# Query-weight staging moved to strided loads, earlier key preparation for the short sequence, and the order of the final normalisation

A Trainium2 kernel in Tile, reviewed for correctness before it was run.

## The reference

~~~python
import math
import jax, jax.numpy as jnp
from jax import lax
import numpy as np
D_MODEL = 1024
BATCH = 1
SEQ = 1024
DEPTH = 1
DEC_BATCH = 1
DEC_SEQ = 512
PAST_LEN = 128
MIX_WIDTH = D_MODEL
MLA_HEADS = 8
QK_NOPE = 64
QK_ROPE = 32
V_HEAD = 64
MLA_WIDTH = MLA_HEADS * V_HEAD
Q_LORA = 256
KV_LORA = 256
FNET_GROUPS = 4
FNET_WIDTH = MIX_WIDTH - MLA_WIDTH
FNET_GROUP_DIM = FNET_WIDTH // FNET_GROUPS
IN_COLS = Q_LORA + KV_LORA + QK_ROPE + FNET_WIDTH
D_FF = 2816
CONV_W = 3
ROPE_THETA = 10000.0
RMS_EPS = 1e-6
Q_BLOCK = 128
ATTN_SCALE = 1.0 / math.sqrt(QK_NOPE + QK_ROPE)
kernel_name = "hybrid_mla_fnet_convffn_encoder"
def rmsnorm(x, g):
    xf = x.astype(jnp.float32)
    out = xf * lax.rsqrt(jnp.mean(xf * xf, axis=-1, keepdims=True) + RMS_EPS)
    return (out * g.astype(jnp.float32)).astype(x.dtype)
def rope_tables(seq_len):
    pos = jnp.arange(seq_len, dtype=jnp.float32)
    inv_freq = ROPE_THETA ** (-jnp.arange(0, QK_ROPE, 2, dtype=jnp.float32) / QK_ROPE)
    ang = pos[:, None] * inv_freq[None, :]
    return jnp.cos(ang), jnp.sin(ang)
def apply_rope(x, cos, sin):
    xf = x.astype(jnp.float32)
    x1, x2 = jnp.split(xf, 2, axis=-1)
    out = jnp.concatenate([x1 * cos - x2 * sin, x2 * cos + x1 * sin], axis=-1)
    return out.astype(x.dtype)
def mla(c_q, c_kv, k_rope_raw, g_q, w_uq, g_kv, w_ukv):
    b, s, _ = c_q.shape
    cos, sin = rope_tables(s)
    q = (rmsnorm(c_q, g_q) @ w_uq).reshape(b, s, MLA_HEADS, QK_NOPE + QK_ROPE)
    q_nope = q[..., :QK_NOPE]
    q_rope = apply_rope(q[..., QK_NOPE:], cos[None, :, None, :], sin[None, :, None, :])
    kv = (rmsnorm(c_kv, g_kv) @ w_ukv).reshape(b, s, MLA_HEADS, QK_NOPE + V_HEAD)
    k_nope = kv[..., :QK_NOPE]
    v = kv[..., QK_NOPE:]
    k_rope = apply_rope(k_rope_raw, cos[None], sin[None])
    nb = s // Q_BLOCK
    qn_blk = q_nope.reshape(b, nb, Q_BLOCK, MLA_HEADS, QK_NOPE).transpose(1, 0, 2, 3, 4)
    qr_blk = q_rope.reshape(b, nb, Q_BLOCK, MLA_HEADS, QK_ROPE).transpose(1, 0, 2, 3, 4)
    def block(args):
        qn, qr = args
        scores = (jnp.einsum('bqhd,bkhd->bhqk', qn, k_nope, preferred_element_type=jnp.float32)
                  + jnp.einsum('bqhr,bkr->bhqk', qr, k_rope, preferred_element_type=jnp.float32)) * ATTN_SCALE
        probs = jax.nn.softmax(scores, axis=-1).astype(v.dtype)
        return jnp.einsum('bhqk,bkhd->bqhd', probs, v)
    out = lax.map(block, (qn_blk, qr_blk))
    return out.transpose(1, 0, 2, 3, 4).reshape(b, s, MLA_WIDTH)
def fourier_mix(u, w_fnet):
    b, s, _ = u.shape
    ug = u.reshape(b, s, FNET_GROUPS, FNET_GROUP_DIM).astype(jnp.float32)
    fr = jnp.fft.fftn(ug, axes=(1, 3), norm="ortho").real.astype(u.dtype)
    out = jnp.einsum('bsgc,gcd->bsgd', fr, w_fnet)
    return out.reshape(b, s, FNET_WIDTH)
def dwconv_centred(h, w, bias):
    s = h.shape[1]
    half = CONV_W // 2
    hp = jnp.pad(h, ((0, 0), (half, half), (0, 0)))
    out = bias
    for j in range(CONV_W):
        out = out + hp[:, j:j + s, :] * w[j]
    return out
def conv_ffn(h, w_gate, w_up, conv_w, conv_b, w_down):
    gate = dwconv_centred(h @ w_gate, conv_w, conv_b)
    act = jax.nn.gelu(gate, approximate=True) * (h @ w_up)
    return act @ w_down
def trunk(x, g_pre_mix, w_in, g_q, w_uq, g_kv, w_ukv, w_fnet, w_out, g_post_mix,
          g_pre_ffn, w_gate, w_up, conv_w, conv_b, w_down, g_post_ffn):
    for l in range(DEPTH):
        h = rmsnorm(x, g_pre_mix[l])
        p = h @ w_in[l]
        c_q = p[..., :Q_LORA]
        c_kv = p[..., Q_LORA:Q_LORA + KV_LORA]
        k_rope = p[..., Q_LORA + KV_LORA:Q_LORA + KV_LORA + QK_ROPE]
        f_in = p[..., Q_LORA + KV_LORA + QK_ROPE:]
        a = mla(c_q, c_kv, k_rope, g_q[l], w_uq[l], g_kv[l], w_ukv[l])
        f = fourier_mix(f_in, w_fnet[l])
        mix = jnp.concatenate([a, f], axis=-1) @ w_out[l]
        x = x + rmsnorm(mix, g_post_mix[l])
        h = rmsnorm(x, g_pre_ffn[l])
        x = x + rmsnorm(conv_ffn(h, w_gate[l], w_up[l], conv_w[l], conv_b[l], w_down[l]), g_post_ffn[l])
    return x
def setup_inputs(seed: int = 0) -> dict:
    key = jax.random.key(seed)
    ks = jax.random.split(key, 20)
    f32 = jnp.float32
    def nrm(k, shape, fan_in):
        return jax.random.normal(k, shape, f32) * (fan_in ** -0.5)
    def gain(k, dim):
        return 1.0 + 0.02 * jax.random.normal(k, (DEPTH, dim), f32)
    return {
        "x_prompt": jax.random.normal(ks[0], (BATCH, SEQ, D_MODEL), f32),
        "x_sample": jax.random.normal(ks[1], (DEC_BATCH, DEC_SEQ, D_MODEL), f32),
        "g_pre_mix": gain(ks[2], D_MODEL),
        "w_in": nrm(ks[3], (DEPTH, D_MODEL, IN_COLS), D_MODEL),
        "g_q": gain(ks[4], Q_LORA),
        "w_uq": nrm(ks[5], (DEPTH, Q_LORA, MLA_HEADS * (QK_NOPE + QK_ROPE)), Q_LORA),
        "g_kv": gain(ks[6], KV_LORA),
        "w_ukv": nrm(ks[7], (DEPTH, KV_LORA, MLA_HEADS * (QK_NOPE + V_HEAD)), KV_LORA),
        "w_fnet": nrm(ks[8], (DEPTH, FNET_GROUPS, FNET_GROUP_DIM, FNET_GROUP_DIM), FNET_GROUP_DIM),
        "w_out": nrm(ks[9], (DEPTH, MIX_WIDTH, D_MODEL), MIX_WIDTH),
        "g_post_mix": gain(ks[10], D_MODEL),
        "g_pre_ffn": gain(ks[11], D_MODEL),
        "w_gate": nrm(ks[12], (DEPTH, D_MODEL, D_FF), D_MODEL),
        "w_up": nrm(ks[13], (DEPTH, D_MODEL, D_FF), D_MODEL),
        "conv_w": nrm(ks[14], (DEPTH, CONV_W, D_FF), CONV_W),
        "conv_b": 0.01 * jax.random.normal(ks[15], (DEPTH, D_FF), f32),
        "w_down": nrm(ks[16], (DEPTH, D_FF, D_MODEL), D_FF),
        "g_post_ffn": gain(ks[17], D_MODEL),
    }
def reference(x_prompt, x_sample, g_pre_mix, w_in, g_q, w_uq, g_kv, w_ukv, w_fnet, w_out,
              g_post_mix, g_pre_ffn, w_gate, w_up, conv_w, conv_b, w_down, g_post_ffn):
    y_prompt = trunk(x_prompt, g_pre_mix, w_in, g_q, w_uq, g_kv, w_ukv, w_fnet, w_out, g_post_mix,
                     g_pre_ffn, w_gate, w_up, conv_w, conv_b, w_down, g_post_ffn)
    y_sample = trunk(x_sample, g_pre_mix, w_in, g_q, w_uq, g_kv, w_ukv, w_fnet, w_out, g_post_mix,
                     g_pre_ffn, w_gate, w_up, conv_w, conv_b, w_down, g_post_ffn)
    return (y_prompt, y_sample)
_drawn_inputs = setup_inputs
def setup_inputs(seed=0):
    import zlib
    import numpy as np
    out = dict(_drawn_inputs(seed))
    spreads = {}
    factors = {'g_pre_mix': 3.33,
     'g_q': 8.0,
     'g_kv': 8.0,
     'g_post_mix': 3.536,
     'g_pre_ffn': 3.388,
     'conv_b': 22.834,
     'g_post_ffn': 17.762}
    for name, (base, spread) in spreads.items():
        noise = np.random.default_rng([zlib.crc32(name.encode()), seed]).standard_normal(out[name].shape)
        drawn = base * np.exp(spread * noise) if base else spread * noise
        out[name] = __import__('jax').numpy.asarray(drawn.astype(out[name].dtype))
    for name, factor in factors.items():
        out[name] = (out[name] * factor).astype(out[name].dtype)
    return out
~~~

## The kernel before

This version passed the check below.

Parts that the change does not touch are left out, as marked.

~~~python
import math
from contextlib import ExitStack
import concourse.bass as bass
import concourse.tile as tile
from concourse import mybir
from concourse.masks import make_identity
from concourse._compat import with_exitstack
F32 = mybir.dt.float32
F32R = mybir.dt.float32r
AF = mybir.ActivationFunctionType
ALU = mybir.AluOpType
AX = mybir.AxisListType
PSUM = bass.MemoryType.PSUM
DRAM = bass.MemoryType.DRAM
P = 128
D = 1024
KT = D // P
S_LONG = 1024
S_SHORT = 512
HEADS = 8
NOPE = 64
ROPE = 32
LORA = 256
GROUPS = 4
D_FF = 2816
NJ = D_FF // P
EPS = 1e-6
ORDER = (7, 0, 1, 2, 3, 4, 5, 6)
ATTN_SCALE = 1.0 / math.sqrt(NOPE + ROPE)
NPG = 51
# ... lines 31 to 35 left out
def kernel_body(
    ctx: ExitStack,
    tc: tile.TileContext,
    x_prompt, x_sample, g_pre_mix, w_in, g_q, w_uq, g_kv, w_ukv, w_fnet, w_out,
    g_post_mix, g_pre_ffn, w_gate, w_up, conv_w, conv_b, w_down, g_post_ffn,
    t_rope, t_sel, t_dft, t_dft_l, t_dft_s,
    y_prompt, y_sample,
):
    nc = tc.nc
    w_in, w_uq, w_ukv, w_fnet, w_out = w_in[0], w_uq[0], w_ukv[0], w_fnet[0], w_out[0]
    w_gate, w_up, conv_w, w_down = w_gate[0], w_up[0], conv_w[0], w_down[0]
    sb = ctx.enter_context(tc.tile_pool(name="sb", bufs=1))
    psp = ctx.enter_context(tc.tile_pool(name="psp", bufs=1, space=PSUM))
    dr = ctx.enter_context(tc.tile_pool(name="dr", bufs=1, space=DRAM))
# ... lines 50 to 53 left out
    def pg(shape, dt, base):
        return sb.tile(shape, dt, tag="pg", bufs=NPG, name=nm(base))
    def small(base, n=1, bufs=8):
        return sb.tile([P, n], F32, tag=f"sm_{base}", bufs=bufs, name=nm(base))
    def ps1(base):
        return psp.tile([P, 512], F32, tag="ps", bufs=4, name=nm(base))
    def ps2(base):
        return psp.tile([P, 1024], F32, tag="ps2", bufs=2, name=nm(base))
    def f32(ap):
        return ap.bitcast(F32)
    mm = nc.tensor.matmul
    def load(dst, src):
        nc.sync.dma_start(dst, src)
    def store(dst, src):
        nc.sync.dma_start(dst, src)
    pending = [[], []]
    def store_later(dst, src):
        pending[1].append((dst, src))
    def flush(keep=0):
        pending[0] += pending[1][:0 if keep else len(pending[1])]
        for dst, src in pending[0]:
            store(dst, src)
        pending[:] = [pending[1] if keep else [], []]
    def split(hi, lo, src, lo_eng=None):
        nc.scalar.copy(hi, src)
        (lo_eng or nc.gpsimd).tensor_tensor(out=lo, in0=src, in1=f32(hi), op=ALU.subtract)
    ident = sb.tile([P, P], F32, name="ident")
    make_identity(nc, ident)
    sel = sb.tile([P, P], F32, name="sel")
    mhalf = sb.tile([P, 2], F32, name="mhalf")
    nc.vector.memset(mhalf, -0.5)
    mone = sb.tile([P, 1], F32, name="mone")
    nc.vector.memset(mone, -1.0)
    par = sb.tile([P, P], F32, name="par")
    first_row = {}
    def load_params(col, entries):
        rows = pg([P, P], F32, "parr")
        row = 0
        for keys, ap, n in entries:
            load(rows[row:row + n, :], ap.rearrange("(k p) -> k p", p=P))
            step = n // len(keys)
            for i, key in enumerate(keys):
# ... lines 96 to 102 left out
    def param(key, i):
        c = first_row[key] + i
        return par[:, c:c + 1]
    def rstd(ss, n, cols=1):
        v = small("v", cols)
        nc.vector.tensor_scalar(out=v, in0=ss, scalar1=1.0 / n, scalar2=EPS, op0=ALU.mult, op1=ALU.add)
# ... lines 109 to 119 left out
    def seq(x, y, S, tdft, name):
# ... lines 121 to 124 left out
        q.mixT = dr.tile([D, S], F32, name=f"mixT_{name}")
        q.x1 = dr.tile([S, D], F32, name=f"x1_{name}")
# ... lines 127 to 132 left out
    def load_x(q, c, blocks=range(4)):
        xs = []
        for b in blocks:
            t0 = c * 512 + b * P
            xb = pg([P, D], F32, "xb")
            load(xb, q.x[t0:t0 + P, :])
            xs.append(xb)
        return xs
    def norm_x(xs):
        for xb in xs:
            junk = pg([P, D], F32, "junk")
            ss = small("ss")
            nc.scalar.activation(junk, xb, AF.Square, accum_out=ss)
            r = rstd(ss, D)
            nc.vector.tensor_scalar(out=xb, in0=xb, scalar1=r, scalar2=None, op0=ALU.mult)
    def prep_win(w, k, raw, eng):
        hi = pg([P, 1024], F32R, "winh")
        lo = pg([P, 1024], F32R, "winl")
        split(hi, lo, raw, eng)
        w.t.append((hi, lo))
    def load_win(k):
        raw = pg([P, 1024], F32, "winr")
        load(raw[:, 0:512], w_in[k * P:(k + 1) * P, 0:512])
        load(raw[:, 512:1024], w_in[k * P:(k + 1) * P, 544:1056])
        return raw
    def prep_win_kr(w):
        krr = pg([P, KT, 32], F32, "krr")
        load(krr, w_in[:, 512:544].rearrange("(k p) c -> p k c", p=P))
        w.kr = pg([P, KT, P], F32R, "krw")
        nc.scalar.copy(w.kr[:, :, 0:32], krr)
# ... lines 163 to 190 left out
    def in_finish(q, c, b, o, cb):
# ... lines 192 to 196 left out
        for i in range(2):
            hs = slice(i * LORA, (i + 1) * LORA)
            nc.scalar.activation(cn[:, hs], pc[:, hs], AF.Square, accum_out=ss[:, i:i + 1])
        r = rstd(ss, LORA, 2)
        for i in range(2):
            hs = slice(i * LORA, (i + 1) * LORA)
            nc.vector.tensor_scalar(out=cn[:, hs], in0=pc[:, hs], scalar1=r[:, i:i + 1], scalar2=None, op0=ALU.mult)
        cb.append(cn)
        tb = c * 4 + b
        half = q.KB // 2
# ... lines 207 to 236 left out
    def prep_fourier():
        w = Ctx()
        tb = pg([P, 2, P], F32, "dft")
        load(tb, t_dft.rearrange("t p c -> p t c"))
        wf = pg([P, GROUPS, P], F32, "wf")
        load(wf, w_fnet.rearrange("g p c -> p g c"))
        raw = pg([P, 2, GROUPS * P], F32, "abr")
        for i in range(2):
# ... lines 245 to 248 left out
        w.lo = pg([P, 2, GROUPS * P], F32R, "abl")
        split(w.hi, w.lo, raw)
        return w
    def fourier_load(q, n):
        raw = pg([P, 2, q.tdft.shape[3]], F32, "tr")
        load(raw, q.tdft[n])
        q.traw[n] = raw
    def fourier_table(q, n, eng=None):
# ... lines 257 to 260 left out
        else:
            th = pg([P, 2, w], F32R, "th")
            tl = pg([P, 2, w], F32R, "tl")
        split(th, tl, q.traw[n], eng)
        q.tab[n] = (th, tl)
    def fourier_operand(q, key):
        eh = pg([P, 2, 512], F32R, "eh")
        el = pg([P, 2, 512], F32R, "el")
        split(eh, el, q.fold[key], nc.vector)
        q.ops[key] = (eh, el)
    def fourier_fold(q):
# ... lines 272 to 275 left out
    def fourier_positions(q, g):
        H, Q = q.S // 2, q.S // 4
# ... lines 278 to 299 left out
        for i in range(2):
            src, dh, dl = py[i][:, full], yh[:, :, i, :], yl[:, :, i, :]
            if q.C == 2 and i == 0:
                src = src.rearrange("p (c t j) -> p c t j", c=2, t=2)
                dh, dl = (t.rearrange("p t (j c) -> p c t j", c=2) for t in (dh, dl))
            else:
                src = src.rearrange("p (t j) -> p t j", t=2)
            nc.scalar.copy(dh, src)
            nc.vector.tensor_tensor(out=dl, in0=src, in1=f32(dh), op=ALU.subtract)
        return yh, yl
    def fourier_channels(q, g, w, y):
        S, H, Q = q.S, q.S // 2, q.S // 4
# ... lines 312 to 315 left out
        def product(o, i, yhi, ylo):
            mm(o, w.hi[:, i, gs], yhi, start=True, stop=False)
            mm(o, w.hi[:, i, gs], ylo, start=False, stop=False)
            mm(o, w.lo[:, i, gs], yhi, start=False, stop=True)
        pv = ps1("pv")
        product(pv[:, 0:H], 1, yh2[:, 1, :], yl2[:, 1, :])
        pu = ps1("pu")
        product(pu[:, 0:H], 0, yh2[:, 0, :], yl2[:, 0, :])
        px = ps1("px")
        product(px[:, 0:2], 0, yh2[:, 1, 0:2], yl2[:, 1, 0:2])
        vs = pg([P, H], F32, "vs")
        nc.scalar.mul(vs, pv[:, 0:H], norm)
        nc.vector.memset(vs[:, 0:1], 0.0)
        fT = pg([P, S], F32, "fT")
        def stt(o, a, b, op):
            nc.vector.scalar_tensor_tensor(out=o, in0=a, scalar=norm, in1=b, op0=ALU.mult, op1=op)
        stt(fT[:, 0:H:2], pu[:, 0:Q], vs[:, 0:Q], ALU.subtract)
        stt(fT[:, 1:H:2], pu[:, Q:H], vs[:, Q:H], ALU.subtract)
        stt(fT[:, S - 2:H:-2], pu[:, 1:Q], vs[:, 1:Q], ALU.add)
        stt(fT[:, S - 1:H:-2], pu[:, Q:H], vs[:, Q:H], ALU.add)
        nc.scalar.mul(fT[:, H:H + 1], px[:, 0:1], norm)
        store(q.mixT[512 + g * P:512 + (g + 1) * P, :], fT)
    def fourier_steps(q, w):
        y = [None] * GROUPS
        def positions(g):
            y[g] = fourier_positions(q, g)
        def channels(g):
            fourier_channels(q, g, w, y[g])
        steps = [lambda: positions(0)]
        for g in range(GROUPS):
            if g + 1 < GROUPS:
                steps.append(lambda g=g: positions(g + 1))
            steps.append(lambda g=g: channels(g))
        return steps
    def load_attention(ws, w, cols):
        for kt in range(2):
            raw = pg([P, HEADS, cols], F32, "wqkvr")
            load(raw, w[kt * P:(kt + 1) * P, :].rearrange("p (h c) -> p h c", h=HEADS))
            ws.append(raw)
    def prep_attention_kv(w, wkv):
        w.q, w.k, w.v = [], [], []
        for kt in range(2):
            raw = wkv[kt]
            t = pg([P, 2, HEADS, 64], F32R, "wv")
            split(t[:, 0], t[:, 1], raw[:, :, 64:128], nc.vector)
            w.v.append(t.rearrange("p t h c -> p t (h c)"))
            t = pg([P, 2, HEADS, 64], F32R, "wk")
            for d0, s0, n in ((0, ORDER[0], 1), (1, 0, HEADS - 1)):
                split(t[:, 0, d0:d0 + n], t[:, 1, d0:d0 + n], raw[:, s0:s0 + n, 0:64])
            w.k.append(t.rearrange("p t h c -> p t (h c)"))
    def prep_attention_q(w, wq):
        for kt in range(2):
            raw = wq[kt]
            arr = pg([P, HEADS, P], F32, "wqa")
            for odd in range(2):
                src = raw[:, odd::2, :]
                dst = arr[:, odd::2, :]
                n0, r0 = (0, 64) if odd else (64, 0)
                nc.vector.tensor_copy(dst[:, :, n0:n0 + 64], src[:, :, 0:64])
                nc.vector.tensor_copy(dst[:, :, r0:r0 + 32], src[:, :, 64:96])
                nc.vector.tensor_copy(dst[:, :, r0 + 32:r0 + 48], src[:, :, 80:96])
                nc.vector.tensor_copy(dst[:, :, r0 + 48:r0 + 64], src[:, :, 64:80])
            hi = pg([P, HEADS, P], F32R, "wqh")
            lo = pg([P, HEADS, P], F32R, "wql")
            split(hi, lo, arr)
            w.q.append((hi, lo))
        w.cs = []
        for i in range(2):
            t = pg([P, S_LONG], F32, "cs")
            load(t, t_rope[i])
            w.cs.append(t)
    def attention_values(q, w, blocks=None):
        for b in blocks or range(q.KB):
            c, s = b // 4, slice((b % 4) * P, (b % 4 + 1) * P)
            pv = ps1("pv")
            for kt in range(2):
                ct = q.c[2 + kt][c]
                mm(pv, ct[:, 0, s], w.v[kt][:, 0, :], start=(kt == 0), stop=False)
                mm(pv, ct[:, 0, s], w.v[kt][:, 1, :], start=False, stop=False)
                mm(pv, ct[:, 1, s], w.v[kt][:, 0, :], start=False, stop=(kt == 1))
            t = pg([P, 4, 4, 64], F32R, "vc")
            src = pv.rearrange("p (a b c) -> p a b c", a=4, b=2)
            nc.scalar.copy(t[:, :, 0:4:3, :], src)
            nc.vector.tensor_tensor(out=t[:, :, 1:3, :], in0=src, in1=f32(t[:, :, 0:4:3, :]), op=ALU.subtract)
            q.vc[b] = t.rearrange("p a b c -> p a (b c)")
    def attention_keys(q):
        S, C = q.S, q.C
        for odd in range(2):
            rows = slice(64, P) if odd else slice(0, 64)
            if C == 1:
                t = pg([P, 2, S], F32R, "kt")
                hi, lo = t[:, 0, :], t[:, 1, :]
            else:
                hi, lo = pg([P, S], F32R, "kt"), pg([P, S], F32R, "kt")
            nc.scalar.copy(hi[rows, :], q.kr[rows, :])
            nc.vector.tensor_tensor(out=lo[rows, :], in0=q.kr[rows, :], in1=f32(hi[rows, :]), op=ALU.subtract)
            q.ks.append((hi, lo))
    def project_k(q, w, i):
        for c in range(q.C):
            pk = ps1("pk")
            s0 = i * P
            for kt in range(2):
                ct = q.c[2 + kt][c]
                mm(pk, w.k[kt][:, 0, s0:s0 + P], ct[:, 0, :], start=(kt == 0), stop=False)
                mm(pk, w.k[kt][:, 0, s0:s0 + P], ct[:, 1, :], start=False, stop=False)
                mm(pk, w.k[kt][:, 1, s0:s0 + P], ct[:, 0, :], start=False, stop=(kt == 1))
            cc = slice(c * 512, (c + 1) * 512)
            for odd in (1, 0):
                rows = slice(0, 64) if odd else slice(64, P)
                hi, lo = q.ks[odd]
                nc.scalar.copy(hi[rows, cc], pk[rows, :])
                nc.vector.tensor_tensor(out=lo[rows, cc], in0=pk[rows, :], in1=f32(hi[rows, cc]), op=ALU.subtract)
    def project_q(q, w, h):
        S = q.S
# ... lines 430 to 434 left out
        for c in range(q.C):
            pq = ps1("pq")
            for kt in range(2):
                ct = q.c[kt][c]
                wh, wl = w.q[kt]
                mm(pq, wh[:, h, :], ct[:, 0, :], start=(kt == 0), stop=False)
                mm(pq, wh[:, h, :], ct[:, 1, :], start=False, stop=False)
                mm(pq, wl[:, h, :], ct[:, 0, :], start=False, stop=(kt == 1))
            cc = slice(c * 512, (c + 1) * 512)
            t = pg([P, 512], F32, "qt")
            nc.vector.tensor_tensor(out=t, in0=pq, in1=w.cs[h % 2][:, cc], op=ALU.mult)
            split(hi[:, cc], lo[:, cc], t, nc.vector if q.C == 1 else None)
        q.qt[h] = (hi, lo)
    def scores(q, h, c, b, pr):
        S = q.S
# ... lines 450 to 482 left out
    def attention(seqs, w, late, hooks):
        units = [(q, h, c) for q in seqs for h in ORDER for c in range(q.C)]
        LAG = 4
# ... lines 486 to 492 left out
        for i in range(len(units) + 1):
# ... lines 494 to 501 left out
            for b in range(4):
                if cur is not None:
# ... lines 504 to 512 left out
                    scores(q, h, c, b, pr)
                    prs.append(pr)
                    if after is not None and after[2] == 0:
                        if b == 0:
# ... lines 517 to 519 left out
                        if b == 3 and after[1] == ORDER[0]:
                            attention_keys(after[0])
                            project_k(after[0], w, 0)
                if prev is not None:
                    q, h, c, ps = prev
                    per = q.KB // 4
                    for kb in range(b * per, (b + 1) * per):
                        t = transpose_p(q, ps, kb)
                        if pa is None:
                            pa = ps1("pa")
                        queue.append((q, h, c, kb, t, pa))
                        if len(queue) > LAG:
                            weigh()
# ... lines 533 to 537 left out
    def load_wout(k):
        raw = pg([P, D], F32, "wor")
        load(raw, w_out[k * P:(k + 1) * P, :])
        return raw
    def prep_wout(raw, eng=None):
        hi = pg([P, D], F32R, "woh")
        lo = pg([P, D], F32R, "wol")
        split(hi, lo, raw, eng)
        return hi, lo
    def broadcast_gain(g):
        t = pg([P, D], F32, "gb")
        load(t, g.to_broadcast([P, D]))
        return t
    def mix_load(q, c):
        raws = []
        for k in range(0, KT, 2):
            raw = pg([P, 2, 512], F32, "mtr")
            load(raw, q.mixT[k * P:(k + 2) * P, c * 512:(c + 1) * 512].rearrange("(k p) s -> p k s", p=P))
            raws.append(raw)
        return raws
    def mix_operands(raws):
        mt = []
        for k, raw in enumerate(raws):
            hi = pg([P, 2, 512], F32R, "mth")
            lo = pg([P, 2, 512], F32R, "mtl")
            split(hi, lo, raw, nc.vector if k % 2 else nc.gpsimd)
            mt += [(hi[:, 0], lo[:, 0]), (hi[:, 1], lo[:, 1])]
        return mt
    HALVES = (slice(0, 512), slice(512, 1024))
# ... lines 567 to 576 left out
    def out_finish(q, c, b, pm, gb):
        t0 = c * 512 + b * P
        xb = pg([P, D], F32, "xb")
        load(xb, q.x[t0:t0 + P, :])
        m = pg([P, D], F32, "m")
        ss = small("ss")
        nc.scalar.activation(m, pm, AF.Square, accum_out=ss)
        r = rstd(ss, D)
        nc.vector.scalar_tensor_tensor(out=m, in0=pm, scalar=r, in1=gb, op0=ALU.mult, op1=ALU.mult)
        nc.vector.tensor_tensor(out=xb, in0=xb, in1=m, op=ALU.add)
        store(q.x1[t0:t0 + P, :], xb)
        ss = small("ss")
        nc.scalar.activation(m, xb, AF.Square, accum_out=ss)
        r = rstd(ss, D)
        nc.vector.tensor_scalar(out=m, in0=xb, scalar1=r, scalar2=None, op0=ALU.mult)
        return m
# ... lines 593 to 608 left out
    def combine_right(b11, b12, b21, b22, base, eng, eng2=None):
# ... lines 610 to 614 left out
        return t12, t34
    def operand(src, base, eng):
        t = pg([P, 2, 512], F32R, base)
        split(t[:, 0, :], t[:, 1, :], src, eng)
        return t
    NPAIR = NJ // 2
    A11, A12, A22, S1, S2, S3, S4 = range(7)
    left = [dr.tile([7, P, 768], F32, name=f"left_{p}") for p in range(NPAIR)]
    def load_weight(w, j):
        raw = pg([P, KT, P], F32, "wr")
        load(raw, w[:, j * P:(j + 1) * P].rearrange("(k p) c -> p k c", p=P))
        return raw
    def convolve(g, t, j, S):
# ... lines 628 to 631 left out
    class ShortGateUp:
        AHEAD = 3
# ... lines 634 to 639 left out
        def prepare(self, upto):
            while self.done < min(upto, len(self.order)):
# ... lines 642 to 644 left out
                lo = pg([P, KT, P], F32R, "wl")
                split(hi, lo, raw, nc.vector if kind == "u" else nc.gpsimd)
                self.ready[key] = (hi, lo)
                self.done += 1
# ... lines 649 to 655 left out
        def unit(self, j):
            S = self.q.S
# ... lines 658 to 665 left out
            if j % 2:
                p, H, ta = j // 2, S // 2, self.pair
                s = combine_left(ta[:, 0, 0:H], ta[:, 1, 0:H], ta[:, 0, H:S], ta[:, 1, H:S], "sa", nc.vector)
                o = left[p].rearrange("i p c -> p i c")[:, :, 512:768]
                store_later(o[:, A11:A12 + 1, :], ta[:, :, 0:H])
# ... lines 671 to 673 left out
    class LongGateUp:
# ... lines 675 to 679 left out
        def left(self, kk, hb):
            a = []
            for c in range(2):
                t = pg([P, 2, 512], F32, "ha")
                for i in range(2):
# ... lines 685 to 690 left out
                    else:
                        nc.scalar.activation(t[:, i, :], pt, AF.Copy, scale=param("ffn", k))
                a.append(t)
            s12, s34 = combine_left(a[0][:, 0, :], a[0][:, 1, :], a[1][:, 0, :], a[1][:, 1, :], "hs", nc.vector)
            self.parts = ((A11, a[0][:, 0, :]), (A12, a[0][:, 1, :]), (A22, a[1][:, 1, :]),
                          (S1, s12[:, 0, :]), (S2, s12[:, 1, :]), (S3, s34[:, 0, :]), (S4, s34[:, 1, :]))
        def left_operands(self, kk, n):
            for i, src in self.parts[n]:
                self.a[i][kk] = operand(src, "hl", nc.vector if i % 2 else nc.gpsimd)
        def fetch(self, j):
            if j < NJ and j not in self.raw:
                self.raw[j] = load_weight(w_gate, j), load_weight(w_up, j)
        def weight_steps(self, j):
# ... lines 704 to 710 left out
            def step(n):
                if n == "b11":
                    box["t"] = combine_right(b11, b12, b21, b22, "wt", nc.gpsimd)
                t12, t34 = box["t"]
                src = dict(b11=b11, t2=t12[:, 1, :], b21=b21, t1=t12[:, 0, :], t3=t34[:, 0, :], t4=t34[:, 1, :], b22=b22)[n]
                w[n] = operand(src, "wx", nc.vector if n in ("t1", "b22") else nc.gpsimd)
            return [lambda n=n: step(n) for n in ("b11", "t2", "b21", "t1", "t3", "t4", "b22")]
        def product(self, o, i, w, start, stop):
# ... lines 719 to 722 left out
        def unit(self, j, down=None):
            S = self.q.S
# ... lines 725 to 770 left out
            p, t1, t2 = j // 2, self.t, t
            s = combine_left(t1[:, 0:512], t2[:, 0:512], t1[:, 512:S], t2[:, 512:S], "sa", nc.vector)
            if down is not None:
                down.raw["aw", 0, p] = s[0][:, 0:1, :]
# ... lines 775 to 780 left out
    class Down:
        AHEAD = 9
        BLOCKS = (4, 5, 0, 1, 2, 3)
        ORDER = (
            (S1, "t1", True), (S2, "t2", True), (A22, "t4", True), (A11, (0, 0), True), (A12, (1, 0), False), (S3, "t3", True), (S4, (1, 1), True),
        )
        def __init__(self, short, long):
            self.rows = [(long, b * P, 512 + b * P) for b in range(4)] + [(short, b * P, 256 + b * P) for b in range(2)]
            self.keys = [(n, p) for n in range(7) for p in range(NPAIR)]
            self.done = self.fetched = 0
            self.raw, self.ready, self.comb = {}, {}, {}
        def fetch(self, upto):
            while self.fetched < min(upto, len(self.keys)):
# ... lines 794 to 800 left out
                if what == "t1":
                    t = pg([P, 2, 512], F32, "rb")
                    load(t, rows[:, 0, :].rearrange("p (h c) -> p h c", h=2))
                elif what == "t3":
                    t = pg([P, 2, 512], F32, "rb")
                    load(t, rows[:, :, 512:1024])
                else:
                    j, h = what if not isinstance(what, str) else (1, 1 if what == "t2" else 0)
                    t = pg([P, 512], F32, "rb")
                    load(t, rows[:, j, h * 512:(h + 1) * 512])
                self.raw["b", n, p] = t
                self.fetched += 1
        def left(self, i, ps, cols, base):
            ra = pg([P, len(ps), cols.stop - cols.start], F32, base)
            for z, p in enumerate(ps):
                load(ra[:, z, :], left[p][i, :, cols])
            return ra
        def both(self, ra, base):
            hi, lo = (pg(list(ra.shape), F32R, base) for _ in range(2))
            split(hi, lo, ra, nc.vector)
            return hi, lo
        def right(self, n, p, what):
# ... lines 823 to 904 left out
                            tt(nc.vector, c2[b][:, i, :], bk[b], m[b], ALU.add)
            self.prepare(len(self.keys))
            bk = self.banks()
            flush()
            xb = self.residual(blocks[0], 1)
            for i, b in enumerate(blocks):
                nxt = self.residual(blocks[i + 1], 1) if i < 5 else None
                for p in range(NPAIR):
                    self.products(bk[b], b, self.ready[last, p], p == 0, p == NPAIR - 1)
                    if i < 3 and p in (2, 7):
                        k = blocks[2 * i + p // 7]
                        self.finish_second(k, c2[k])
                self.finish_first(b, bk[b], m5[b], c11[b], ss[b], xb)
                xb = nxt
        def residual(self, b, i):
            q, t0 = self.rows[b][0], self.rows[b][i]
            xb = pg([P, D], F32, "x1")
            load(xb, q.x1[t0:t0 + P, :])
            return xb
        def finish_second(self, b, c):
            q, _, t0 = self.rows[b]
            c = c.rearrange("p i c -> p (i c)")
            xb = self.residual(b, 2)
            ss = small("ss")
            nc.scalar.activation(self.junk, c, AF.Square, accum_out=ss)
            tt(nc.gpsimd, c, c, self.gb, ALU.mult)
            r = rstd(ss, D)
            nc.vector.scalar_tensor_tensor(out=xb, in0=c, scalar=r, in1=xb, op0=ALU.mult, op1=ALU.add)
            store(q.y[t0:t0 + P, :], xb)
        def start_first(self, c, ss):
            nc.scalar.activation(self.junk[:, 0:512], c, AF.Square, accum_out=ss[:, 0:1])
            tt(nc.gpsimd, c, c, self.gb[:, 0:512], ALU.mult)
        def finish_first(self, b, po, u, c11, ss, xb):
            q, t0, _ = self.rows[b]
            c = pg([P, 512], F32, "c12")
            tt(nc.vector, c, po, u, ALU.add)
            nc.scalar.activation(self.junk[:, 0:512], c, AF.Square, accum_out=ss[:, 1:2])
            sa = small("ss")
            tt(nc.vector, sa, ss[:, 0:1], ss[:, 1:2], ALU.add)
            tt(nc.vector if b in self.BLOCKS[-2:] else nc.gpsimd, c, c, self.gb[:, 512:1024], ALU.mult)
            r = rstd(sa, D)
            for h, hs in ((c11, HALVES[0]), (c, HALVES[1])):
                nc.vector.scalar_tensor_tensor(out=xb[:, hs], in0=h, scalar=r, in1=xb[:, hs], op0=ALU.mult, op1=ALU.add)
                store(q.y[t0:t0 + P, hs], xb[:, hs])
    short = seq(x_sample, y_sample, S_SHORT, t_dft_s, "s")
    long = seq(x_prompt, y_prompt, S_LONG, t_dft_l, "l")
    chunks = [(short, 0), (long, 0), (long, 1)]
    win = Ctx()
    win.t = []
    xs, raws = [], []
    for b in range(4):
        xs += load_x(*chunks[0], (b,))
        if b == 0:
            pre = load_params(0, [(("pre",), g_pre_mix[0], KT)])
        raws.append(load_win(b))
    raws += [load_win(k) for k in range(4, KT)]
    hT = [pg([P, 2, 512], F32R, "hT") for _ in range(KT)]
    first = [pair_out(True), pair_out(True)]
    norm_x(xs[0:1])
    finish_params(*pre)
    prep_win(win, 0, raws[0], nc.vector)
    transpose_blocks(xs, 0, (0,), hT[0])
    norm_x(xs[1:2])
    in_products(win, hT, (0,), first[0:1], (0,))
    prep_win(win, 1, raws[1], nc.vector)
    transpose_blocks(xs, 1, (0,), hT[1])
    in_products(win, hT, (0,), first[0:1], (1,))
    prep_win(win, 2, raws[2], nc.gpsimd)
    for k in range(2):
        transpose_blocks(xs, k, (1,), hT[k])
        in_products(win, hT, (1,), first[1:2], (k,))
    for k in range(2, KT):
        transpose_blocks(xs, k, (0, 1), hT[k])
        if k + 1 < KT:
            prep_win(win, k + 1, raws[k + 1], nc.gpsimd if k % 2 else nc.vector)
        in_products(win, hT, (0, 1), first, (k,))
        if k in (2, 3):
            norm_x(xs[k:k + 1])
        if k >= 4:
            for i in (2 * k - 8, 2 * k - 7):
                transpose_blocks(xs, i, (2, 3), hT[i])
    prep_win_kr(win)
    load(sel, t_sel)
    rest = load_params(KT, [
        (("ffn",), g_pre_ffn[0], KT), (("q",), g_q[0], 2), (("kv",), g_kv[0], 2),
        (("w0", "w1", "w2"), conv_w.rearrange("i f -> (i f)"), 3 * NJ), (("cb",), conv_b[0], NJ),
    ])
    cs4 = pg([P, S_LONG], F32, "cs4")
    load(cs4, t_rope[2])
    prev = None
    fs = []
    def between0():
        wf.append(prep_fourier())
        for n in range(2):
            fourier_load(short, n)
            fourier_table(short, n, nc.vector if n % 2 else nc.gpsimd)
        for key in "sd":
            fourier_operand(short, (key, 0))
        fs.extend(fourier_steps(short, wf[0]))
    def between1():
        for f in fs[:3]:
            f()
    def between2():
        for f in fs[3:7]:
            f()
        for n in (0, 2):
            fourier_load(long, n)
    def between3():
        fourier_fold(long)
        fs[7]()
    wf, wkvr, wqr = [], [], []
    wa = Ctx()
    between = [between0, between1, between2, between3]
    for i, (q, c) in enumerate(chunks):
        if i + 1 < len(chunks):
            xs = load_x(*chunks[i + 1])
        cb = Blocks()
        blocks = [0, 1, 2, 3]
        if i == 0:
            for b, o in enumerate(first):
                in_finish(q, c, b, o, cb)
            blocks = [2, 3]
        for b in blocks:
            o = pair_out(not (i == 0 and b == 2))
            in_products(win, hT, (b,), (o,))
            if b == 3 and i + 1 < len(chunks):
                nxt = [transpose_x1(xs, k) for k in range(2)]
            in_finish(q, c, b, o, cb)
            if b == 0 and i == 1:
                finish_params(*rest)
            if b == 0 and prev is not None:
                key_rope_finish(prev[0], prev[1], prev[3])
                transpose_c(*prev[:3])
            if b == 2 and i + 1 < len(chunks):
                norm_x(xs)
            if i == 1 and b == 0:
                load_attention(wkvr, w_ukv, NOPE + 64)
            if i == 1 and b == 1:
                prep_attention_kv(wa, wkvr)
            if i == 2:
                between[b]()
        cur = hT
        if i + 1 < len(chunks):
            hT = nxt + [transpose_x1(xs, k) for k in range(2, KT)]
        else:
            transpose_c(q, c, cb)
        km = key_rope(q, c, win, cur, cs4)
        prev = (q, c, cb, km)
    fourier_load(long, 1)
    load_attention(wqr, w_uq, NOPE + ROPE)
    fourier_table(long, 0)
    fourier_operand(long, ("d", 0))
    fourier_table(long, 2)
    for key in "eo":
        fourier_operand(long, key)
    attention_values(short, wa)
    key_rope_finish(prev[0], prev[1], prev[3])
    fourier_table(long, 1)
    fourier_operand(long, ("d", 1))
    for i, f in enumerate(fourier_steps(long, wf[0])):
        f()
        if i == 1:
            prep_attention_q(wa, wqr)
            attention_keys(short)
    project_k(short, wa, 0)
    project_q(short, wa, ORDER[0])
    gb1 = broadcast_gain(g_post_mix)
    wo = []
    hooks = {}
    def at(unit, f):
        hooks.setdefault(unit, []).append(f)
    box = {}
    raws = {}
    def wload(k):
        raws[k] = load_wout(k)
    def wsplit(k):
        wo.append(prep_wout(raws[k], nc.vector if k % 2 else nc.gpsimd))
    for k, load_at, split_at in (
        (0, (5, 0, 0), (5, 1, 2)), (1, (5, 1, 0), (6, 0, 2)), (2, (6, 1, 2), (7, 0, 0)), (3, (6, 1, 2), (7, 0, 1)),
        (4, (6, 1, 3), (7, 0, 2)), (5, (7, 0, 0), (7, 0, 3)), (6, (7, 0, 1), (7, 1, 0)), (7, (7, 0, 2), (7, 1, 1)),
    ):
        at(("l", *load_at), lambda k=k: wload(k))
        at(("l", *split_at), lambda k=k: wsplit(k))
    for b in range(8):
        at(("s", b // 2, 0, b % 2 * 2), lambda b=b: attention_values(long, wa, (b,)))
    at(("l", 7, 1, 0), lambda: box.update(mr=mix_load(short, 0), mt=[]))
    at(("l", 7, 1, 3), lambda: box["mt"].extend(mix_operands(box["mr"][0:2])))
    gu_short, gu_long = ShortGateUp(short), LongGateUp(long)
    def mix_short():
        mt = box["mt"]
        mt += mix_operands(box["mr"][2:4])
        hb = box["hb"] = []
        for b in range(3):
            hb.append(out_block(short, 0, b, mt, wo, gb1))
            if b == 1:
                gu_short.prepare(2)
        return lambda: hb.append(out_block(short, 0, 3, mt, wo, gb1))
    attention((short, long), wa, mix_short, hooks)
    short.h2 = [[None] for _ in range(KT)]
    transpose_h2(short, 0, box["hb"])
    hb = ([], [])
    steps = {}
    steps[1] = [lambda: box.update(mr=mix_load(long, 0))]
    steps[2] = [lambda: box.update(mt=mix_operands(box["mr"]))]
    def blocks(c, bs):
        for b in bs:
            hb[c].append(out_block(long, c, b, box["mt"], wo, gb1))
    def last_block():
        raws = mix_load(long, 1)
        pm = out_product(3, box["mt"], wo)
        box["mt"] = mix_operands(raws)
        hb[0].append(out_finish(long, 0, 3, pm, gb1))
    steps[3] = [lambda: blocks(0, range(2))]
    steps[4] = [lambda: blocks(0, (2,)), last_block]
    steps[5] = [lambda: blocks(1, range(2))]
    steps[6] = [lambda: blocks(1, range(2, 4))]
    for kk in range(4):
        steps[8 + 3 * kk] = [lambda kk=kk: gu_long.left(kk, hb)]
        steps[9 + 3 * kk] = [lambda kk=kk: gu_long.left_operands(kk, slice(0, 4))]
        steps[10 + 3 * kk] = [lambda kk=kk: gu_long.left_operands(kk, slice(4, 7))]
    steps.setdefault(NJ - 2, []).append(lambda: gu_long.fetch(0))
    steps.setdefault(NJ - 1, []).extend([lambda: [f() for f in gu_long.weight_steps(0)], lambda: gu_long.fetch(1)])
    for j in range(NJ):
        for f in steps.get(j, ()):
            f()
        gu_short.unit(j)
    down = Down(short, long)
    for j in range(NJ):
        gu_long.unit(j, down if j == NJ - 1 else None)
    down.run()
def _tables():
    import numpy as np
    f4 = np.float32
    pos = np.arange(S_LONG, dtype=f4)
    inv = (f4(10000.0) ** (-np.arange(0, ROPE, 2, dtype=f4) / f4(ROPE))).astype(f4)
    ang = (pos[:, None] * inv[None, :]).astype(f4)
    cos, sin = np.cos(ang).T.astype(f4), np.sin(ang).T.astype(f4)
# ... lines 1142 to 1153 left out
    for S in (S_LONG, S_SHORT):
        H, Q = S // 2, S // 4
# ... lines 1156 to 1159 left out
        se[:, 0] = np.where(n % 2, -1.0, 1.0)
        odd = np.concatenate([np.cos(ao), np.sin(ao)], 1).reshape(H // P, P, H)
        if S == S_SHORT:
            even = np.concatenate([np.cos(ae), se], 1).reshape(H // P, P, H)
            t = np.stack([even, odd], 2)
        else:
            even = np.concatenate([np.cos(ae[:, 0::2]), se[:, 0::2], np.cos(ae[:, 1::2]), se[:, 1::2]], 1)[:Q].reshape(Q // P, P, H)
            t = np.concatenate([odd, even]).reshape(3, 2, P, H).transpose(0, 2, 1, 3)
        out.append(np.ascontiguousarray(t).astype(f4))
    return out
_INS = ['x_prompt', 'x_sample', 'g_pre_mix', 'w_in', 'g_q', 'w_uq', 'g_kv', 'w_ukv', 'w_fnet', 'w_out',
        'g_post_mix', 'g_pre_ffn', 'w_gate', 'w_up', 'conv_w', 'conv_b', 'w_down', 'g_post_ffn']
_TABLES = ['t_rope', 't_sel', 't_dft', 't_dft_l', 't_dft_s']
_OUTS = [((1, S_LONG, D), 'float32'), ((1, S_SHORT, D), 'float32')]
def kernel(**inputs):
# ... lines 1175 to 1182 left out
    for name, a in feeds:
        arrays[f"in_{name}_dram"] = a
        args.append(nc.dram_tensor(f"in_{name}_dram", a.shape, _mybir.dt.from_np(a.dtype), kind="ExternalInput").ap())
    for i, (shape, dtype) in enumerate(_OUTS):
        dt = _mybir.dt.from_np(_np.dtype(dtype))
        args.append(nc.dram_tensor(f"out_{i}_dram", shape, dt, kind="ExternalOutput").ap())
# ... lines 1189 to 1193 left out
~~~

## The change

The change takes the per-head reordering of the query up-projection weights off the vector engine. `load_attention_q` loads `w_uq` from DRAM straight into the interleaved layout, so `prep_attention_q` only has to split each tile into high and low parts. These loads are issued during the last input chunk, and the rotary rows of the short sequence's keys are written as soon as its `kr` exists, which shortens the serial stretch before attention. In the last output step `rstd` is issued ahead of the gain multiply, so the scalar chain starts earlier.

~~~diff
--- before.py
+++ after.py
@@ -351,8 +351,17 @@
         for kt in range(2):
             raw = pg([P, HEADS, cols], F32, "wqkvr")
             load(raw, w[kt * P:(kt + 1) * P, :].rearrange("p (h c) -> p h c", h=HEADS))
             ws.append(raw)
+    def load_attention_q(ws):
+        for kt in range(2):
+            arr = pg([P, HEADS, P], F32, "wqa")
+            src = w_uq[kt * P:(kt + 1) * P, :].rearrange("p (h c) -> p h c", h=HEADS)
+            for odd in range(2):
+                n0, r0 = (0, 64) if odd else (64, 0)
+                for to, of, n in ((n0, 0, 64), (r0, 64, 32), (r0 + 32, 80, 16), (r0 + 48, 64, 16)):
+                    load(arr[:, odd::2, to:to + n], src[:, odd::2, of:of + n])
+            ws.append(arr)
     def prep_attention_kv(w, wkv):
         w.q, w.k, w.v = [], [], []
         for kt in range(2):
             raw = wkv[kt]
@@ -364,21 +373,11 @@
                 split(t[:, 0, d0:d0 + n], t[:, 1, d0:d0 + n], raw[:, s0:s0 + n, 0:64])
             w.k.append(t.rearrange("p t h c -> p t (h c)"))
     def prep_attention_q(w, wq):
         for kt in range(2):
-            raw = wq[kt]
-            arr = pg([P, HEADS, P], F32, "wqa")
-            for odd in range(2):
-                src = raw[:, odd::2, :]
-                dst = arr[:, odd::2, :]
-                n0, r0 = (0, 64) if odd else (64, 0)
-                nc.vector.tensor_copy(dst[:, :, n0:n0 + 64], src[:, :, 0:64])
-                nc.vector.tensor_copy(dst[:, :, r0:r0 + 32], src[:, :, 64:96])
-                nc.vector.tensor_copy(dst[:, :, r0 + 32:r0 + 48], src[:, :, 80:96])
-                nc.vector.tensor_copy(dst[:, :, r0 + 48:r0 + 64], src[:, :, 64:80])
             hi = pg([P, HEADS, P], F32R, "wqh")
             lo = pg([P, HEADS, P], F32R, "wql")
-            split(hi, lo, arr)
+            split(hi, lo, wq[kt])
             w.q.append((hi, lo))
         w.cs = []
         for i in range(2):
             t = pg([P, S_LONG], F32, "cs")
@@ -940,10 +939,10 @@
             tt(nc.vector, c, po, u, ALU.add)
             nc.scalar.activation(self.junk[:, 0:512], c, AF.Square, accum_out=ss[:, 1:2])
             sa = small("ss")
             tt(nc.vector, sa, ss[:, 0:1], ss[:, 1:2], ALU.add)
+            r = rstd(sa, D)
             tt(nc.vector if b in self.BLOCKS[-2:] else nc.gpsimd, c, c, self.gb[:, 512:1024], ALU.mult)
-            r = rstd(sa, D)
             for h, hs in ((c11, HALVES[0]), (c, HALVES[1])):
                 nc.vector.scalar_tensor_tensor(out=xb[:, hs], in0=h, scalar=r, in1=xb[:, hs], op0=ALU.mult, op1=ALU.add)
                 store(q.y[t0:t0 + P, hs], xb[:, hs])
     short = seq(x_sample, y_sample, S_SHORT, t_dft_s, "s")
@@ -1008,8 +1007,9 @@
         for f in fs[3:7]:
             f()
         for n in (0, 2):
             fourier_load(long, n)
+        load_attention_q(wqr)
     def between3():
         fourier_fold(long)
         fs[7]()
     wf, wkvr, wqr = [], [], []
@@ -1034,8 +1034,10 @@
                 finish_params(*rest)
             if b == 0 and prev is not None:
                 key_rope_finish(prev[0], prev[1], prev[3])
                 transpose_c(*prev[:3])
+                if i == 1:
+                    attention_keys(short)
             if b == 2 and i + 1 < len(chunks):
                 norm_x(xs)
             if i == 1 and b == 0:
                 load_attention(wkvr, w_ukv, NOPE + 64)
@@ -1050,9 +1052,8 @@
             transpose_c(q, c, cb)
         km = key_rope(q, c, win, cur, cs4)
         prev = (q, c, cb, km)
     fourier_load(long, 1)
-    load_attention(wqr, w_uq, NOPE + ROPE)
     fourier_table(long, 0)
     fourier_operand(long, ("d", 0))
     fourier_table(long, 2)
     for key in "eo":
@@ -1064,9 +1065,8 @@
     for i, f in enumerate(fourier_steps(long, wf[0])):
         f()
         if i == 1:
             prep_attention_q(wa, wqr)
-            attention_keys(short)
     project_k(short, wa, 0)
     project_q(short, wa, ORDER[0])
     gb1 = broadcast_gain(g_post_mix)
     wo = []
~~~

## The check

The check is the build for the chip, then a run in the instruction-level simulator with its race detector on. The run must end, and the outputs must be finite and agree with the reference within bounds. The ways it can end:

A. it passes
B. a data race: two accesses to the same memory (SBUF, PSUM or DRAM) that nothing orders, a PSUM bank conflict among them
C. a semaphore race: a wait that different increments can meet, or an increment or clear that is not ordered with a wait and can change what the wait sees
D. deadlock or hang: instructions wait on each other for ever, whether the build finds the cycle, the simulator stops, or the run times out
E. NaN or inf turns up in an output or on the way
F. wrong values: finite, but they differ from the reference by more than the check allows
G. a read of memory that was never written or still holds another tile's data, or an access out of bounds
H. the build refuses the kernel: no space, an operand or instruction that the hardware rules do not allow, or a check of the builder such as low-precision accumulation
I. the chip stops the program with an error

## The review, before the run

**Slots of tag `pg` (51 pages), the main risk.** Every large tile takes one page at its first write, in code order. Two lifetimes grow.
- `attention_keys(short)` now runs at `i == 1, b == 0`. It takes two `kt` pages and ends the life of `short.kr`, so one page more is held until the old call site.
- The two `wqa` pages live from `between2`, where two `wqkvr` pages used to start only after the loop.

**End of chunk 1, the tightest place.** `hT = nxt + [...]` builds eight new pages while `key_rope(q, c, win, cur, cs4)` still needs the old eight. The hidden parts have to be inferred; `cb` is assumed to pack two blocks per page.
- The pages already held are `win` 16, `w.kr` 1, old `hT` 8, `cs4` 1, `xs` 4, short fold 2, short `c` 4, `ks` 2, long fold 2, `cb` 2 and `w.v`/`w.k` 4, which makes 46.
- Up to k=6, seven new `hT` pages make 53, against 52 before the change.
- In strict code order both versions exceed 51, so the version that passed already depends on later ready work overtaking a blocked write.
- That work is the remaining transposes, which write only PSUM; those of k=7 are the last readers of `xs` and release its four pages.
- If each transpose takes one `ps` buffer, the blocked k=5,6,7 hold three of the four, and `key_rope` takes the fourth. Without the release of `xs`, it fits with nothing to spare, and one more hidden page would close the way out. This place deserves the least trust.

**Chunk 2.** At `between0` the count passes 51 at the first short table; before the change it passed 51 slightly later, at the second. The way out is the same in both versions.
- `in_products` for b=1..3 writes `ps2`. `in_finish` for b=1 should need no new page, because it fills the second halves of the `cb` and difference pages.
- Both `ps2` buffers can then serve b=2 and b=3. The 16 `win` pages are released, leaving about 36.
- `between2` with the long tables and the two `wqa` pages then stays near 45.

**After the loop.** The early `ks` costs one page, but `prep_attention_q` no longer needs a raw tile and an `arr` together. After `w.cs` about 49 pages are held in both versions. `fourier_channels` adds `vs` and `fT` for 51, as before.

**The new loads.** For odd and even heads `(n0, 0, 64), (r0, 64, 32), (r0 + 32, 80, 16), (r0 + 48, 64, 16)` repeat the four removed copies exactly. The destinations are disjoint and cover columns 0..127 of all eight heads, so `split(hi, lo, wq[kt])` reads no unwritten byte.
- Both sides are `[128, 4, n]`, F32, with a contiguous last dimension.
- Each load is 512 runs. The Trainium skill's "DMA: Bandwidth & Descriptors" gives one descriptor per contiguous run and a limit of 65,535 per engine, so this is far inside.
- Partitions come from dimension 0 on the SBUF side. `w_uq` is already `w_uq[0]`, and `wqr` is bound before `between2` is called.
- The tile dependencies order all eight loads of each `arr` before the split.

**Early keys.** At `i == 1, b == 0`, `prev[0]` is `short`, which has one chunk. `key_rope_finish(prev[0], prev[1], prev[3])` stands immediately above, so `kr` is complete. The call happens once, because the old one is removed, so `q.ks` keeps its two entries. `project_k` later writes the other 64 rows of each tile, and scores read after that. The vector subtract uses the same start partition for both SBUF inputs, as it did before.

**Final normalisation.** `rstd(sa, D)` depends only on `sa`; the moved multiply touches `c` and `self.gb`. `scalar_tensor_tensor` still follows both. The small tags have eight buffers.

**Numerics, PSUM, semaphores.** The values are the same bits in the same layout. No new PSUM tile, accumulation group or manual semaphore appears.

Chances: A 0.78, B 0.02, C 0.01, D 0.13, E 0.01, F 0.01, G 0.01, H 0.02, I 0.01.
Forecast: A

## The result

The version passed the check.

## An earlier try

An earlier version of this change deadlocked:

~~~text
DeadlockException: Deadlock detected!
Tile hT_207_1059 (needed by I-1060, InstActivation from kernel.py::117) is waiting for a slot of tag 'pg' of pool 'sb' (bufs=51); all of that tag's slots are held by cT_151_750, cT_153_758, cT_155_766, cT_157_774, cn_142_726, cn_171_909, cs4_78_398, fd_98_491, fs_97_490, hT_117_580, hT_119_588, hT_124_607, hT_126_615, hT_128_623, hT_130_631, hT_132_639, hT_134_647, hT_200_1033, hT_202_1041, kr_148_741, krw_76_384, winh_29_144, winh_36_166, winh_39_180, winh_44_209, winh_51_238, winh_58_267, winh_63_298, winh_68_329, winl_30_145, winl_37_167, winl_40_181, winl_45_210, winl_52_239, winl_59_268,  [cut]
Tile hT_214_1086 (needed by I-1087, InstMatmult from kernel.py::115) is waiting for a slot of tag 'ps' of pool 'psp' (bufs=4); all of that tag's slots are held by hT_206_1054, hT_208_1062, hT_210_1070, hT_212_1078.
Tile pc_269_1375 (needed by I-1376, InstMatmult from kernel.py::184) is waiting for a slot of tag 'ps2' of pool 'psp' (bufs=2); all of that tag's slots are held by pc_220_1121, pc_252_1253.
If the tiles on a line above must be live at the same time, raise bufs= for their tag or give some of them another tag.
[cut]
~~~

From that version to this one:

~~~diff
--- before.py
+++ after.py
@@ -346,47 +346,45 @@
             if g + 1 < GROUPS:
                 steps.append(lambda g=g: positions(g + 1))
             steps.append(lambda g=g: channels(g))
         return steps
     def load_attention(ws, w, cols):
         for kt in range(2):
             raw = pg([P, HEADS, cols], F32, "wqkvr")
             load(raw, w[kt * P:(kt + 1) * P, :].rearrange("p (h c) -> p h c", h=HEADS))
             ws.append(raw)
+    def load_attention_q(ws):
+        for kt in range(2):
+            arr = pg([P, HEADS, P], F32, "wqa")
+            src = w_uq[kt * P:(kt + 1) * P, :].rearrange("p (h c) -> p h c", h=HEADS)
+            for odd in range(2):
+                n0, r0 = (0, 64) if odd else (64, 0)
+                for to, of, n in ((n0, 0, 64), (r0, 64, 32), (r0 + 32, 80, 16), (r0 + 48, 64, 16)):
+                    load(arr[:, odd::2, to:to + n], src[:, odd::2, of:of + n])
+            ws.append(arr)
     def prep_attention_kv(w, wkv):
         w.q, w.k, w.v = [], [], []
         for kt in range(2):
             raw = wkv[kt]
             t = pg([P, 2, HEADS, 64], F32R, "wv")
             split(t[:, 0], t[:, 1], raw[:, :, 64:128], nc.vector)
             w.v.append(t.rearrange("p t h c -> p t (h c)"))
             t = pg([P, 2, HEADS, 64], F32R, "wk")
             for d0, s0, n in ((0, ORDER[0], 1), (1, 0, HEADS - 1)):
                 split(t[:, 0, d0:d0 + n], t[:, 1, d0:d0 + n], raw[:, s0:s0 + n, 0:64])
             w.k.append(t.rearrange("p t h c -> p t (h c)"))
     def prep_attention_q(w, wq):
         for kt in range(2):
-            raw = wq[kt]
-            arr = pg([P, HEADS, P], F32, "wqa")
-            for odd in range(2):
-                src = raw[:, odd::2, :]
-                dst = arr[:, odd::2, :]
-                n0, r0 = (0, 64) if odd else (64, 0)
-                nc.vector.tensor_copy(dst[:, :, n0:n0 + 64], src[:, :, 0:64])
-                nc.vector.tensor_copy(dst[:, :, r0:r0 + 32], src[:, :, 64:96])
-                nc.vector.tensor_copy(dst[:, :, r0 + 32:r0 + 48], src[:, :, 80:96])
-                nc.vector.tensor_copy(dst[:, :, r0 + 48:r0 + 64], src[:, :, 64:80])
             hi = pg([P, HEADS, P], F32R, "wqh")
             lo = pg([P, HEADS, P], F32R, "wql")
-            split(hi, lo, arr)
+            split(hi, lo, wq[kt])
             w.q.append((hi, lo))
         w.cs = []
-    def load_rope(w):
         for i in range(2):
             t = pg([P, S_LONG], F32, "cs")
             load(t, t_rope[i])
             w.cs.append(t)
     def attention_values(q, w, blocks=None):
         for b in blocks or range(q.KB):
             c, s = b // 4, slice((b % 4) * P, (b % 4 + 1) * P)
             pv = ps1("pv")
             for kt in range(2):
@@ -936,20 +934,20 @@
             nc.scalar.activation(self.junk[:, 0:512], c, AF.Square, accum_out=ss[:, 0:1])
             tt(nc.gpsimd, c, c, self.gb[:, 0:512], ALU.mult)
         def finish_first(self, b, po, u, c11, ss, xb):
             q, t0, _ = self.rows[b]
             c = pg([P, 512], F32, "c12")
             tt(nc.vector, c, po, u, ALU.add)
             nc.scalar.activation(self.junk[:, 0:512], c, AF.Square, accum_out=ss[:, 1:2])
             sa = small("ss")
             tt(nc.vector, sa, ss[:, 0:1], ss[:, 1:2], ALU.add)
+            r = rstd(sa, D)
             tt(nc.vector if b in self.BLOCKS[-2:] else nc.gpsimd, c, c, self.gb[:, 512:1024], ALU.mult)
-            r = rstd(sa, D)
             for h, hs in ((c11, HALVES[0]), (c, HALVES[1])):
                 nc.vector.scalar_tensor_tensor(out=xb[:, hs], in0=h, scalar=r, in1=xb[:, hs], op0=ALU.mult, op1=ALU.add)
                 store(q.y[t0:t0 + P, hs], xb[:, hs])
     short = seq(x_sample, y_sample, S_SHORT, t_dft_s, "s")
     long = seq(x_prompt, y_prompt, S_LONG, t_dft_l, "l")
     chunks = [(short, 0), (long, 0), (long, 1)]
     win = Ctx()
     win.t = []
     xs, raws = [], []
@@ -1004,18 +1002,19 @@
         fs.extend(fourier_steps(short, wf[0]))
     def between1():
         for f in fs[:3]:
             f()
     def between2():
         for f in fs[3:7]:
             f()
         for n in (0, 2):
             fourier_load(long, n)
+        load_attention_q(wqr)
     def between3():
         fourier_fold(long)
         fs[7]()
     wf, wkvr, wqr = [], [], []
     wa = Ctx()
     between = [between0, between1, between2, between3]
     for i, (q, c) in enumerate(chunks):
         if i + 1 < len(chunks):
             xs = load_x(*chunks[i + 1])
@@ -1030,28 +1029,26 @@
             in_products(win, hT, (b,), (o,))
             if b == 3 and i + 1 < len(chunks):
                 nxt = [transpose_x1(xs, k) for k in range(2)]
             in_finish(q, c, b, o, cb)
             if b == 0 and i == 1:
                 finish_params(*rest)
             if b == 0 and prev is not None:
                 key_rope_finish(prev[0], prev[1], prev[3])
                 transpose_c(*prev[:3])
+                if i == 1:
+                    attention_keys(short)
             if b == 2 and i + 1 < len(chunks):
                 norm_x(xs)
             if i == 1 and b == 0:
                 load_attention(wkvr, w_ukv, NOPE + 64)
             if i == 1 and b == 1:
                 prep_attention_kv(wa, wkvr)
-            if i == 1 and b == 1:
-                load_attention(wqr, w_uq, NOPE + ROPE)
-            if i == 1 and b == 2:
-                prep_attention_q(wa, wqr)
             if i == 2:
                 between[b]()
         cur = hT
         if i + 1 < len(chunks):
             hT = nxt + [transpose_x1(xs, k) for k in range(2, KT)]
         else:
             transpose_c(q, c, cb)
         km = key_rope(q, c, win, cur, cs4)
         prev = (q, c, cb, km)
@@ -1062,20 +1059,19 @@
     for key in "eo":
         fourier_operand(long, key)
     attention_values(short, wa)
     key_rope_finish(prev[0], prev[1], prev[3])
     fourier_table(long, 1)
     fourier_operand(long, ("d", 1))
     for i, f in enumerate(fourier_steps(long, wf[0])):
         f()
         if i == 1:
-            load_rope(wa)
-            attention_keys(short)
+            prep_attention_q(wa, wqr)
     project_k(short, wa, 0)
     project_q(short, wa, ORDER[0])
     gb1 = broadcast_gain(g_post_mix)
     wo = []
     hooks = {}
     def at(unit, f):
         hooks.setdefault(unit, []).append(f)
     box = {}
     raws = {}
~~~

## Which parts matter

Each of these was run through the same check:

- the change without its part at lines 368 to 380 (from `raw = wq[kt]`) of the kernel before: gave wrong values ("output 0 (1, 1024, 1024): relative error 1.114e+00 (under 2e-2 is asked for); farthest at (0, 221, 542): -43.123199462890625 for 60.74428176879883 / output 1 (1, 512, 1024): relative error 1.111e+00 (under 2e-2 is asked for); farthest at (0, 46, 636): -18.063579559326172 for 80.6209945678711")
- the change without its part at lines 944 to 945 (from `tt(nc.vector if b in self.BLOCKS[-2:] else nc.gpsimd, c, c, self.gb[:,`) of the kernel before: passed the check

## Why

**Pages at the end of chunk 1.** This is the place that decides between a pass and a deadlock. In code order `hT = nxt + [transpose_x1(xs, k) for k in range(2, KT)]` stands before `km = key_rope(q, c, win, cur, cs4)`. The new `hT` tiles want pages while the eight old `hT` pages still wait for that later reader.

The earlier try shows how this closes. `hT_200` and `hT_202` match the two tiles of `nxt`, so `hT_207` is the page for k=2.
- Its activation waits for a `pg` slot. The holders include the eight old tiles, `hT_117` to `hT_134`.
- The `ps` tiles `hT_206`, `hT_208`, `hT_210` and `hT_212` are k=2 to 5, each waiting to be copied into a page. They fill all four `ps` buffers, and `hT_214` for k=6 waits behind them.
- `key_rope` comes later in code, and it is what would release the old pages. That it also needs a `ps` buffer is an inference, because its body is not shown.

**The count.** The review's inventory for this version is 46 pages before any new `hT`. The earlier try kept `kr` instead of two `kt` pages (one fewer) and also held `wqh` and `wql` for both `kt` (four more), so 49. With `nxt` that is 51, and the third new `hT` is the one refused, which is the tile in the log. The list is cut, so the `wqh`/`wql` pages are inferred from the code. The visible part names one `fs` and one `fd` page, so the two long fold pages are inferred as well.

For this version 46 plus 2 is 48, so on this count k=2, 3 and 4 get pages and give back their PSUM. Only k=5 and 6 block, on two of four `ps` buffers, which leaves room for the k=7 transposes, and these release the four `xs` pages. The pass agrees with that.

On this count the relief comes from moving `prep_attention_q(wa, wqr)` back after the loop and loading in `between2`, one chunk later, so that no query-weight page is held at this point. In code order `in_products` for b=3 of that chunk still reads the `win` pages after `between2`. One further page held here would block three copies, k=4 to 6, on three of the four `ps` buffers, but the k=7 transposes would still run and release the four `xs` pages; that is not run.

The log's advice to raise `bufs` has little room. If a page is 4 KiB, 51 pages are 204 KiB, and the Trainium skill's "SBUF — State Buffer" gives about 208 KiB usable.

**Layout of the query weights.** `load_attention_q` writes columns in the order of the four removed copies, so `split(hi, lo, wq[kt])` must not reorder again. The run that kept the old copies gave relative errors of about 1.11 on both outputs.

Tracing it, heads with `odd` = 1 survive a second pass: the nope part stays at 0, and 64, 80 and 96 map consistently. For `odd` = 0, `n0` is 64, so the second pass copies columns 0:64, the rotary part, into the nope place. Half the heads are wrong, for both sequences.

**Early keys.** `attention_keys(short)` follows `key_rope_finish(prev[0], prev[1], prev[3])` in the same branch, and Tile orders the reads of `q.kr` after its writes. The guard `i == 1` and the removed later call keep `q.ks` at one pair. No run isolates this move.

**Final normalisation.** `r = rstd(sa, D)` and the multiply into `c` touch different tiles. The version with the old order also passed, so this part does not bear on correctness.

**Not settled.** The hidden bodies fix the true page count and the PSUM use of `key_rope`. The earlier try differs in several places at once, so no single move is isolated. The chunk 2 count at `between0` rests on inference and the pass.

## On a chip

The pass says nothing about whether the change saves time: the new loads move runs of 64 to 256 bytes, and the Trainium skill's "DMA: Bandwidth & Descriptors" puts line rate at 512 bytes and above. No run on a chip is shown, so agreement there is also open.

## The review in hindsight

The review was right, and the decisive step was the count at the end of chunk 1. It read the total of 53 against 51 as dependent on overtaking, then asked which PSUM buffers the blocked transposes would hold: "the blocked k=5,6,7 hold three of the four, and `key_rope` takes the fourth".

The earlier deadlock supports both halves. Adjusting the same inventory for that try gives exactly 51 after `nxt`, and the log shows four blocked transposes holding all four `ps` buffers.

The caution "one more hidden page would close the way out" leaves out the four `xs` pages that the k=7 transposes release, and it is not run.

The column-order check, "repeat the four removed copies exactly", was also well placed: the run that kept the copies returned wrong values. The review treated the new loads and the simplified split as one contract, which is what that run shows.

The chunk 2 argument is weaker. It says `in_finish` "should need no new page" without a visible line, and only the pass supports it.

## What to carry to other kernels

When a change moves work earlier in a kernel that runs near its slot limit, count the pages held at each point where new tiles are written before the old ones have had their last reader. Then count the second resource: each blocked copy may keep a PSUM buffer, and a deadlock can follow when the releasing work needs such a buffer and none is left. When a layout step moves from copies into the loads, remove the copies in the same change, since applying the permutation twice can run to the end and give wrong values.
